# A change to a kernel

A Trainium2 kernel in raw Bass. Each change is traced through the code before it is run; then its result is given, and at the end why.

## The inputs

From the reference program:

~~~python
D_MODEL = 1024
BATCH = 1
SEQ = 512
DEPTH = 2
N_MIXERS = 2
EPS = 1e-6
SSM_EXPAND = 2
SSM_D_INNER = SSM_EXPAND * D_MODEL
SSM_HEAD_DIM = 64
SSM_HEADS = SSM_D_INNER // SSM_HEAD_DIM
SSM_GROUPS = 8
SSM_HEADS_PER_GROUP = SSM_HEADS // SSM_GROUPS
SSM_STATE = 128
SSM_CONV = 4
SSM_CHUNK = 128
SSM_BC_DIM = SSM_GROUPS * SSM_STATE
SSM_CONV_DIM = SSM_D_INNER + 2 * SSM_BC_DIM
SSM_IN_DIM = SSM_D_INNER + SSM_CONV_DIM + SSM_HEADS
ATT_HEAD_DIM = 64
ATT_Q_HEADS = D_MODEL // ATT_HEAD_DIM
ATT_KV_HEADS = 4
ATT_GQA = ATT_Q_HEADS // ATT_KV_HEADS
ATT_WIDTH = ATT_Q_HEADS * ATT_HEAD_DIM
ATT_KV_WIDTH = ATT_KV_HEADS * ATT_HEAD_DIM
ATT_IN_DIM = 2 * ATT_WIDTH + 2 * ATT_KV_WIDTH
WINDOW = 128
ATT_BLOCK = 128
ROPE_THETA = 500000.0
ROPE_DIM = ATT_HEAD_DIM // 4
N_SSM_LAYERS = (DEPTH + 1) // 2
N_ATT_LAYERS = DEPTH // 2
N_META = 16
BLOCK_Q = 128
ROPE_THETA_2 = 10000.0
RMS_EPS = 1e-6
DA_HEADS = 8
DA_HEAD_DIM = 64
DSA_HEADS = 16
DSA_HEAD_DIM = 64
IDX_HEADS = 8
def setup_inputs(seed=0):
    out = dict(first_inputs(seed))
    for name, value in second_inputs(seed + 1).items():
        if name != "x":
            out[name + "_2"] = value
    return out
def setup_inputs(seed=0):
    import zlib
    import numpy as np
    out = dict(_drawn_inputs(seed))
    spreads = {}
    factors = {'att_sinks': 5.256,
     'da_norm_2': 3.997,
     'da_lambda_q1_2': 8.0,
     'da_lambda_k1_2': 3.408,
     'da_lambda_q2_2': 2.951,
     'da_subln_2': 5.237,
     'dsa_norm_2': 6.074,
     'dsa_idx_k_norm_2': 8.0,
     'ffn_norm_2': 4.202,
     'ffn_conv_b_2': 4.296}
    for name, (base, spread) in spreads.items():
        noise = np.random.default_rng([zlib.crc32(name.encode()), seed]).standard_normal(out[name].shape)
        drawn = base * np.exp(spread * noise) if base else spread * noise
        out[name] = __import__('jax').numpy.asarray(drawn.astype(out[name].dtype))
    for name, factor in factors.items():
        out[name] = (out[name] * factor).astype(out[name].dtype)
    return out
~~~

## The kernel

This version passes the check below. Parts that the changes do not touch are left out, as marked.

~~~python
import concourse.bass as bass
from concourse import mybir
from contextlib import ExitStack
import numpy as np
F32 = mybir.dt.float32
F32R = mybir.dt.float32r
BF16 = mybir.dt.bfloat16
I32 = mybir.dt.int32
ACT = mybir.ActivationFunctionType
ALU = mybir.AluOpType
AX = mybir.AxisListType
P = 128
DM = 1024
KT = DM // P
SEQ = 512
META = 16
T2 = SEQ + META
HALF = T2 // 2
NEG = -1e30
# ... lines 20 to 22 left out
CHUNKS = SEQ // P
SSM_HEADS = 32
RPG = SSM_HEADS // GROUPS
KV = 4
FF = 2816
FT = FF // P
FK = FT // 2
TOPK = 128
TILES = [(a, min(P, T2 - a)) for a in range(0, T2, P)]
LAMBDA_INIT = 0.2
V_PRE, V_POST, V_GATE, V_CB = 0, 16, 32, 48
# ... lines 34 to 52 left out
    before = np.where(np.arange(P)[None] > np.arange(P)[:, None], 0, NEG).astype(np.float32)
# ... lines 54 to 63 left out
class Steps:
    def __init__(self, sem):
        self.sem, self.per, self.base, self.k = sem, 0, 0, 0
    def begin(self, i):
        self.base, self.k = i * self.per, 0
# ... lines 69 to 71 left out
    def settle(self, eng):
        eng.wait_ge(self.sem, self.base + self.k)
# ... lines 74 to 76 left out
class Stream:
    def __init__(self, iterations, units, kt, source, dmas=1):
        self.iterations, self.units, self.kt, self.source, self.dmas = iterations, units, kt, source, dmas
        self.depth = 3 if units % 3 == 0 else 2
        self.slots, self.pre = [2 * d * kt * P for d in range(self.depth)], 0
        assert iterations == 1 or units % self.depth == 0
# ... lines 83 to 87 left out
class Core:
    def __init__(self, nc, a, out, ctx):
        self.nc, self.a, self.out, self.ctx = nc, a, out, ctx
        sb = self.sb
        self.SLOTS = 6
        self.ring = sb("ring", [P, self.SLOTS * KT * P])
        self.parts = sb("parts", [P, self.SLOTS * KT * P], F32R)
# ... lines 95 to 99 left out
        self.ident, self.ones, self.tri = c[:, 0:P], c[:, P:2 * P], c[:, 2 * P:3 * P]
        self.rot1, self.rot2 = c[:, 3 * P:4 * P], c[:, 4 * P:5 * P]
        self.maskf = c[:, 5 * P:7 * P]
# ... lines 103 to 105 left out
        self.maskb = sb("maskb", [P, 2 * P], BF16)
# ... lines 107 to 112 left out
        self.dexp = sb("dexp", [P, 16])
        self.nsink = sb("nsink", [P, 16])
        self.wdt = sb("wdt", [P, KT, SSM_HEADS])
# ... lines 116 to 121 stand in the diff
        self.split = 0
        self.loads = [0] * self.SLOTS
        self.project_done, self.project_free, self.project_half = (self.sem("project_" + x) for x in ("done", "free", "half"))
        self.projected = self.halved = 0
        self.acc, self.sq, self.rstd = sb("norm_acc", [P, T2]), sb("norm_sq", [P, T2]), sb("norm_rstd", [P, T2])
        names = ("high", "low", "squared", "accumulated", "summed", "rstd_steps", "post_steps", "normalised")
        self.nsem = {x: self.sem("norm_" + x) for x in names}
        self.ncount = {x: 0 for x in names}
# ... lines 130 to 133 left out
    def sb(self, name, shape, dt=F32, ctx=None):
        return (ctx or self.ctx).enter_context(self.nc.sbuf_tensor(name, shape, dt))
    def sem(self, name):
        return self.ctx.enter_context(self.nc.semaphore(name))
    def col(self, c):
        return self.vec[:, c:c + 1] if isinstance(c, int) else self.vec[:, bass.ds(c, 1)]
    def slot(self, u, kt):
        return self.ring[:, u * kt * P:(u + 1) * kt * P]
    def part(self, st, u, low):
        at = st.slots[u % st.depth] + low * st.kt * P
        return self.parts[:, at:at + st.kt * P]
    def load(self, sp, st, i, u, refill=False):
        if refill:
            sp.wait_ge(self.w_low, st.first + st.units * (i - 1) + u + 1)
# ... lines 148 to 152 left out
        st.base = list(self.loads)
        st.first = self.split
# ... lines 155 to 157 left out
    def stream(self, sp, st, nxt):
# ... lines 159 to 162 left out
        if nxt is not None:
            for u in range(nxt.units):
                over = [x for x in range(st.units) if x == u or x * st.kt < (u + 1) * nxt.kt and u * nxt.kt < (x + 1) * st.kt]
                if over:
                    sp.wait_ge(self.w_low, st.first + st.units * (st.iterations - 1) + over[-1] + 1)
                self.load(sp, nxt, 0, u)
    def high(self, act, st, at):
        if at is None:
            return
        i, u = at
        act.wait_ge(self.loaded[u], st.base[u] + 16 * st.dmas * (i + 1))
        self.nc.scalar.activation(self.part(st, u, 0), self.slot(u, st.kt), ACT.Copy).then_inc(self.w_high, 1)
    def low(self, pool, st, at):
        if at is None:
            return
        i, u = at
        pool.wait_ge(self.w_high, st.first + st.units * i + u + 1)
        self.nc.gpsimd.tensor_tensor(self.part(st, u, 1), self.slot(u, st.kt), self.part(st, u, 0).bitcast(F32), ALU.subtract).then_inc(self.w_low, 1)
    def low_on_vector(self, dve, st, at):
        if at is None:
            return
        i, u = at
        dve.wait_ge(self.w_high, st.first + st.units * i + u + 1)
        self.nc.vector.tensor_tensor(self.part(st, u, 1), self.slot(u, st.kt), self.part(st, u, 0).bitcast(F32), ALU.subtract).then_inc(self.w_low, 1)
    def split_ready(self, pe, st, i, u):
        pe.wait_ge(self.w_low, st.first + st.units * i + u + 1)
# ... lines 189 to 195 left out
    def product(self, st, u, out, x, start=True, stop=True, before=None, tiles=None):
        hi, lo = self.part(st, u, 0), self.part(st, u, 1)
# ... lines 198 to 207 left out
class Spread:
    def __init__(self, k, kt, x, high, low):
        self.k, self.kt, self.x, self.high, self.low = k, kt, x, high, low
        self.base = dict(k.ncount)
        k.ncount["high"] += kt
        k.ncount["low"] += kt
    def act(self, act, f):
        k = self.k
        k.nc.scalar.activation(self.high(f), self.x(f), ACT.Copy).then_inc(k.nsem["high"], 1)
    def dve(self, dve, f):
        k = self.k
        dve.wait_ge(k.nsem["high"], self.base["high"] + f + 1)
        k.nc.vector.tensor_tensor(self.low(f), self.x(f), self.high(f).bitcast(F32), ALU.subtract).then_inc(k.nsem["low"], 1)
    def ready(self, pe, f):
        pe.wait_ge(self.k.nsem["low"], self.base["low"] + f + 1)
    def parts(self, c, n):
        return lambda f: (self.high(f)[:, c:c + n], self.low(f)[:, c:c + n])
def cols(w, r0, kt, c, n=P):
# ... lines 226 to 230 left out
def setup(k, first, tables):
    nc, a, ps = k.nc, k.a, k.ps
    with ExitStack() as ctx:
        def sb(n, s, d=F32):
            return k.sb(n, s, d, ctx)
# ... lines 236 to 246 left out
        def put(tile, r, src, n, w=P, c=0):
# ... lines 248 to 270 left out
        with nc.Block() as block:
            @block.sync
            def _(sp):
# ... lines 274 to 283 left out
            def _(pool):
# ... lines 285 to 291 left out
            def _(pe):
# ... lines 293 to 308 left out
            def _(act):
# ... lines 310 to 314 left out
            def _(dve):
                steps = Steps(k.sem("setup_steps"))
                def do(ins):
                    steps.mark(ins)
                    steps.settle(dve)
# ... lines 320 to 338 left out
class Tables:
    def __init__(self, k):
        self.k = k
        w = k.wide
        self.posi, self.ang, self.turns = w[:, 0, 0:SEQ].bitcast(I32), w[:, 1, 0:SEQ], w[:, 2, 0:SEQ]
        self.lam = w[:, 3, 0:256].rearrange("p (j d) -> p j d", j=4)
        self.lprod, self.lsum = w[:, 4, 0:128].rearrange("p (j d) -> p j d", j=2), w[:, 5, 0:2]
        self.s_small, self.s_v, self.s_a = k.sem("small_loaded"), k.sem("tables_vector"), k.sem("tables_scalar")
        self.steps = Steps(k.sem("table_steps"))
        k.tables_loaded = self.s_small
    def act(self, act):
        nc, k = self.k.nc, self.k
        act.wait_ge(self.s_v, 1)
        nc.scalar.activation(k.drow[:, 3, :], k.drow[:, 2, :], ACT.Exp).then_inc(self.s_a, 1)
        nc.scalar.activation(self.lsum, self.lsum, ACT.Exp).then_inc(self.s_a, 1)
        act.wait_ge(self.s_v, 3)
        nc.scalar.activation(k.sin1[:], self.ang, ACT.Sin).then_inc(self.s_a, 1)
        nc.scalar.activation(k.cos1[:], self.turns, ACT.Sin).then_inc(self.s_a, 1)
# ... lines 357 to 359 left out
        def do(ins):
            steps.mark(ins)
            steps.settle(dve)
# ... lines 363 to 388 left out
class Norm:
    def __init__(self, k, src, kt, T, gain, dst, post=None, parts=None):
        self.spread = Spread(k, kt, dst, *parts) if parts else None
        self.k, self.src, self.kt, self.T, self.gain, self.dst, self.post = k, src, kt, T, gain, dst, post
        self.base = dict(k.ncount)
        c = k.ncount
        c["summed"] += 1 + (kt if post else 0)
        c["rstd_steps"] += 4 if post else 2
        c["squared"] += kt if post else 0
        c["post_steps"] += 2 * kt if post else 0
        c["normalised"] += kt
# ... lines 400 to 402 left out
    def sum_over_partitions(self, T, bank, x, first=True, last=True):
# ... lines 404 to 407 left out
    def pe(self, pe):
        k, n, at = self.k, self.k.nsem, self.base
# ... lines 410 to 421 left out
        pe.wait_ge(self.k.nsem["normalised"], self.base["normalised"] + f + 1)
    def rms(self, act, j, T, bank, summed):
        nc, k, n, at = self.k.nc, self.k, self.k.nsem, self.base
        act.wait_ge(n["summed"], at["summed"] + summed)
        total = k.ps[:, bank, :] if T == SEQ else k.ps[:, bank:bank + 2, 0:HALF]
        nc.scalar.activation(self.view(k.sq, T), total, ACT.Ln, scale=1.0 / (self.kt * P), bias=k.eps[:]).then_inc(n["rstd_steps"], 1)
        act.wait_ge(n["rstd_steps"], at["rstd_steps"] + 2 * j + 1)
        nc.scalar.activation(k.rstd[:, 0:T], k.sq[:, 0:T], ACT.Exp, scale=-0.5).then_inc(n["rstd_steps"], 1)
    def act(self, act):
        nc, n, at = self.k.nc, self.k.nsem, self.base
        nc.scalar.preload_act_table_set("natural_log_exp_and_others")
        if not self.post:
            self.rms(act, 0, self.T, 6, 1)
            self.high(act)
            return
        self.rms(act, 0, SEQ, 5, 1)
        for f in range(self.kt):
            act.wait_ge(n["post_steps"], at["post_steps"] + 2 * f + 2)
            if f >= 4:
                act.wait_ge(n["summed"], at["summed"] + f - 2)
            nc.scalar.activation(self.post[4][:, f % 4, :], self.src(f), ACT.Square).then_inc(n["squared"], 1)
        self.rms(act, 1, self.T, 6, 1 + self.kt)
        self.high(act)
    def high(self, act):
        if self.spread:
            for f in range(self.kt):
                act.wait_ge(self.k.nsem["normalised"], self.base["normalised"] + f + 1)
                self.spread.act(act, f)
    def dve(self, dve):
        nc, k, n, at = self.k.nc, self.k, self.k.nsem, self.base
        dve.wait_ge(n["rstd_steps"], at["rstd_steps"] + 2)
        if self.post:
            y, gain, res, tmp, _ = self.post
            for f in range(self.kt):
                if f >= 2:
                    dve.wait_ge(n["post_steps"], at["post_steps"] + 2 * f - 2)
                nc.vector.scalar_tensor_tensor(tmp[:, f % 2, :], y(f), k.col(gain + f), k.rstd[:, 0:SEQ], ALU.mult, ALU.mult).then_inc(n["post_steps"], 1)
                dve.wait_ge(n["post_steps"], at["post_steps"] + 2 * f + 1)
                nc.vector.tensor_tensor(res(f), res(f), tmp[:, f % 2, :], ALU.add).then_inc(n["post_steps"], 1)
            dve.wait_ge(n["rstd_steps"], at["rstd_steps"] + 4)
        for f in range(self.kt):
            nc.vector.scalar_tensor_tensor(self.dst(f), self.src(f), k.col(self.gain + f), k.rstd[:, 0:self.T],
                                           ALU.mult, ALU.mult).then_inc(n["normalised"], 1)
            if self.spread and f:
                self.spread.dve(dve, f - 1)
        if self.spread:
            self.spread.dve(dve, self.kt - 1)
class StepSizes:
    def __init__(self, k, dts, ctx):
        self.k, self.dts = k, dts
        self.n = CHUNKS * SSM_HEADS
        self.raw, self.e, self.u, self.r, self.big = (
            k.sb("dt_" + x, [P, CHUNKS, SSM_HEADS], F32, ctx) for x in ("raw", "e", "u", "r", "big"))
        self.w_hi, self.w_lo = k.sb("dt_w_hi", [P, KT, SSM_HEADS], F32R, ctx), k.sb("dt_w_lo", [P, KT, SSM_HEADS], F32R, ctx)
        self.rows = k.sb("dt_rows", [SSM_HEADS, SEQ], F32, ctx)
        self.s_pe, self.s_act = k.sem("dt_products"), k.sem("dt_scalar")
        self.s_split, self.s_rows = k.sem("dt_split"), k.sem("dt_rows_stored")
        self.steps = Steps(k.sem("dt_steps"))
# ... lines 480 to 526 left out
        def do(ins):
            steps.mark(ins)
            steps.settle(dve)
# ... lines 530 to 555 left out
def ssm(k, st, nxt, pre, tables):
    nc, ps = k.nc, k.ps
    v = nc.vector
    with ExitStack() as ctx:
        def sb(n, s, d=F32):
            return k.sb("ssm_" + n, s, d, ctx)
# ... lines 562 to 567 left out
        scratch = nc.dram_tensor("prefix_rows", (SSM_HEADS, SEQ), F32, kind="Internal").ap()
        s_stored, s_bc = k.sem("ssm_prefix_stored"), [k.sem(f"ssm_prefix_loaded{c}") for c in range(CHUNKS)]
        hs, ht, yg = sb("state", [P, 2 * P]), sb("statet", [P, 2 * P]), sb("yg", [P, SEQ])
        sem = {x: k.sem("ssm_" + x) for x in (
            "lin_done", "lin_free", "tap", "conv", "silu", "group", "tr", "cb", "xt", "xd", "cbm", "seg", "m",
            "bt", "ebc", "dec", "cs", "y", "state", "gate")}
# ... lines 574 to 581 left out
        TR, CB, Y, S = ps[:, 2, :], ps[:, 3, :], (ps[:, 5, :], ps[:, 6, :]), ps[:, 7, :]
# ... lines 583 to 586 left out
        def gated(s, j):
            return k.wide[:, bass.ds(2 * s + j, 1), 0:SEQ].rearrange("p a t -> p (a t)")
        with nc.Block() as block:
            @block.sync
            def _(sp):
                def prefix(s, c, refill=True):
# ... lines 593 to 598 left out
                    src = scratch[bass.ds(RPG * s, RPG), c * P:(c + 1) * P].unsqueeze(0).to_broadcast([P, RPG, P])
# ... lines 600 to 617 left out
            def _(pe):
                def piece(i, p):
                    k.split_ready(pe, st, i, p)
                    wait(pe, sem["lin_free"], 6 * i + p - 1)
                    first = isinstance(i, int) and i == p == 0
# ... lines 623 to 673 left out
            def _(act):
# ... lines 675 to 746 left out
            def _(dve):
                def do(ins):
                    steps.mark(ins)
                    steps.settle(dve)
# ... lines 751 to 851 left out
class Deferred:
    def __init__(self, k, gain, st, s_free, freed, last, waiting, low_on_vector):
        self.norm = Norm(k, lambda f: k.res[:, f, :], KT, T2, gain, None)
        k.ncount["normalised"] -= KT
        self.k, self.gain, self.st, self.last, self.waiting = k, gain, st, last, waiting
        self.s_free, self.freed, self.low_on_vector = s_free, freed, low_on_vector
        self.spread = Spread(k, KT, None, lambda f: k.h_parts[:, f, :], lambda f: k.h_parts[:, KT + f, :])
    def high(self, act, f):
        k = self.k
        k.nc.scalar.activation(self.spread.high(f), k.res[:, f, :], ACT.Copy, scale=k.col(self.gain + f)).then_inc(k.nsem["high"], 1)
    def low(self, dve, f):
        k, s = self.k, self.spread
        dve.wait_ge(k.nsem["high"], s.base["high"] + f + 1)
        k.nc.vector.scalar_tensor_tensor(s.low(f), k.res[:, f, :], k.col(self.gain + f), s.high(f).bitcast(F32),
                                         ALU.mult, ALU.subtract).then_inc(k.nsem["low"], 1)
    def square(self, act, f):
        k = self.k
        k.nc.scalar.activation(k.sq[:], k.res[:, f, :], ACT.Square).then_inc(k.nsem["squared"], 1)
    def add(self, dve, f):
        k, n, at = self.k, self.k.nsem, self.norm.base
        dve.wait_ge(n["squared"], at["squared"] - KT + f + 1)
        k.nc.vector.tensor_tensor(k.acc[:], k.acc[:], k.sq[:], ALU.add).then_inc(n["accumulated"], 1)
        dve.wait_ge(n["accumulated"], at["accumulated"] - KT + f + 1)
    def act(self, act):
        k, st = self.k, self.st
        act.wait_ge(self.s_free, self.freed)
        self.high(act, KT - 1)
        self.square(act, KT - 1)
        for u in range(st.pre, st.depth):
            k.high(act, st, (0, u))
        k.nc.scalar.preload_act_table_set("natural_log_exp_and_others")
        self.norm.rms(act, 0, T2, 6, 1)
    def dve(self, dve):
        k, st = self.k, self.st
        self.last(dve)
        self.low(dve, KT - 1)
        self.add(dve, KT - 1)
        for u in range(st.pre, st.depth if self.low_on_vector else 0):
# ... lines 890 to 895 stand in the diff
def project(k, name, st, nxt, ksplit, x, parts, T, store, stored, pre=None, given=None, gain=None, low_on_vector=True):
    nc, ps = k.nc, k.ps
    hs = halves(T)
# ... lines 899 to 904 left out
    n = k.nsem
    spread = given.spread if given else pre.spread if pre else Spread(k, st.kt * ksplit, x, *parts)
# ... lines 907 to 914 left out
    after = None if gain is None else Deferred(k, gain, nxt, s_free, per * st.iterations + b_done, lambda dve: take(dve, st.iterations - 1, tiles - 1),
                                               nxt.pre, low_on_vector)
    with nc.Block() as block:
        @block.sync
        def _(sp):
            k.stream(sp, st, nxt)
        @block.tensor
        def _(pe):
            def step(i):
                for u in range(st.units):
                    tile, part = divmod(u, ksplit)
                    k.split_ready(pe, st, i, u)
                    for b, (c, w) in enumerate(hs):
# ... lines 928 to 930 left out
                        first = isinstance(i, int) and tile == b == 0
# ... lines 932 to 944 left out
        def _(act):
            def step(i):
                for u in range(st.units):
# ... lines 948 to 959 left out
                    if part == ksplit - 1:
# ... lines 961 to 963 left out
                        else:
                            nc.scalar.activation(k.sq[:, 0:T], stored(tiles * i + tile), ACT.Square).then_inc(n["squared"], 1)
# ... lines 966 to 984 left out
        def _(dve):
# ... lines 986 to 1027 left out
def swa(k, st, nxt, pre):
    nc, ps = k.nc, k.ps
    v = nc.vector
    with ExitStack() as ctx:
        def sb(n, s, d=F32):
            return k.sb("swa_" + n, s, d, ctx)
        raw, rop = sb("raw", [P, 3, SEQ]), sb("roped", [P, 3, SEQ])
# ... lines 1035 to 1039 left out
        sem = {x: k.sem("swa_" + x) for x in (
            "lin_done", "lin_free", "rot", "rope", "vtr", "v", "s", "masked", "nm", "es", "pn", "t", "pt", "pv", "out")}
        steps = Steps(k.sem("swa_steps"))
        S = ps[:, 2:4, :].rearrange("p b (x j) -> p (b x) j", x=2)
# ... lines 1044 to 1048 left out
        with nc.Block() as block:
            @block.sync
            def _(sp):
                k.stream(sp, st, nxt)
            @block.tensor
            def _(pe):
                def piece(i, q):
                    k.split_ready(pe, st, i, q)
                    wait(pe, sem["lin_free"], 6 * i + q - 1)
                    first = isinstance(i, int) and i == q == 0
# ... lines 1059 to 1129 left out
            def _(act):
                def evict(i, q):
                    act.wait_ge(sem["lin_done"], 6 * i + q + 1)
                    k.high(act, st, st.after(i, q, st.depth))
                    src = ps[:, q % 2, :]
# ... lines 1135 to 1180 left out
            def _(dve):
                def do(ins):
                    steps.mark(ins)
                    steps.settle(dve)
                def step(s):
# ... lines 1186 to 1222 left out
                    for j in range(2):
                        v.tensor_tensor(k.wide[:, bass.ds(2 * s + j, 1), 0:SEQ].rearrange("p a t -> p (a t)"), O[j],
                                        gate[:, bass.ds(2 * s + j, 1), :].rearrange("p a t -> p (a t)"), ALU.mult).then_inc(sem["out"], 1)
# ... lines 1226 to 1233 left out
def pairs(k, name, st, nxt, diff, pre=None, mb=None, vall=None, head=None):
    sync_first, pool_first, pe_first, act_first, dve_first = head or (lambda engine: None,) * 5
    nc, ps = k.nc, k.ps
# ... lines 1237 to 1243 left out
    else:
        parts = [(j // 2, halved[j % 2]) for j in range(8)]
        slots = [parts[0:2]] + [parts[j:j + 1] for j in range(2, 8)]
    with ExitStack() as ctx:
        def sb(n, s, d=F32):
            return k.sb(f"{name}_{n}", s, d, ctx)
        raw = k.wide[:, 8:10, :] if diff else k.wide[:, 20:22, :]
        rop, t1, t2 = k.wide[:, 10:12, :], k.wide[:, 12:14, :], k.wide[:, 14, :]
# ... lines 1252 to 1256 left out
        osq, lnv, rstd = (k.wide[:, j, :] for j in range(19, 22)) if diff else (None,) * 3
        def head(s):
            return k.wide[:, bass.ds(s, 1), :].rearrange("p a t -> p (a t)")
        sem = {x: k.sem(f"{name}_{x}") for x in (
# ... lines 1261 to 1264 left out
        S = ps[:, 2:6, :].rearrange("p (c x) j -> p c (x j)", c=2)
# ... lines 1266 to 1268 left out
        def mask(n):
            c, nq = TILES[n]
            return sheet[0:nq, SEQ - c:SEQ + nq] if diff else mb[0:nq, n, 0:c + nq]
        O = ps[:, 7, :] if diff else ps[:, 3, P:3 * P]
        def blocks(n):
            return [(b, *TILES[b]) for b in range(n + 1)]
        with nc.Block() as block:
            @block.sync
            def _(sp):
                sync_first(sp)
# ... lines 1279 to 1288 stand in the diff
                def piece(i, q, tiles):
                    u, b = divmod(q, 2)
# ... lines 1291 to 1293 left out
                    first = pre and isinstance(i, int) and i == q == 0
                    m = k.product(st, u, ps[:, b, 0:HALF], k.hx(b * HALF, HALF), before=(lambda f: pre.ready(pe, f)) if first else None, tiles=tiles)
# ... lines 1296 to 1312 left out
                def scores(s, n):
                    c, nq = TILES[n]
                    N = c + nq
# ... lines 1316 to 1330 left out
                def trans(s, n):
                    _, nq = TILES[n]
                    if n == 0:
                        pe.wait_ge(sem["v"], s + 1)
                        if diff:
                            wait(pe, sem["rstd"], 3 * s - 2)
# ... lines 1337 to 1345 left out
                def pv(s, n):
                    _, nq = TILES[n]
# ... lines 1348 to 1418 left out
            def _(act):
# ... lines 1420 to 1448 left out
                def store_pt(s, n):
                    _, nq = TILES[n]
# ... lines 1451 to 1468 left out
                    nc.scalar.activation(both(lnv), ps[:, 6:8, 0:HALF], ACT.Copy).then_inc(sem["rstd"], 1)
                def rms(s):
                    act.wait_ge(sem["rstd"], 3 * s + 1)
                    nc.scalar.activation(lnv, lnv, ACT.Ln, scale=1.0 / P, bias=k.eps[:]).then_inc(sem["rstd"], 1)
                    act.wait_ge(sem["rstd"], 3 * s + 2)
                    wait(act, sem["out"], s)
                    nc.scalar.activation(rstd, lnv, ACT.Exp, scale=-0.5).then_inc(sem["rstd"], 1)
# ... lines 1476 to 1526 left out
            def _(dve):
                dve_first(dve)
                def do(ins):
                    steps.mark(ins)
                    steps.settle(dve)
                def head_norm(s):
                    dve.wait_ge(sem["rstd"], 3 * s + 3)
                    v.scalar_tensor_tensor(head(s), head(s), k.sub8[:], rstd,
                                           ALU.mult, ALU.mult).then_inc(sem["out"], 1)
                def step(s, norm=True):
# ... lines 1537 to 1541 left out
                    for q in range(2):
                        dve.wait_ge(sem["rot"], 2 * s + q + 1)
                        do(v.tensor_tensor(both(t2), ps[:, 4 - 2 * q:6 - 2 * q, 0:HALF], both(sin), ALU.mult))
                        v.tensor_tensor(rop[:, q, :], t1[:, q, :], t2, ALU.add).then_inc(sem["rope"], 1)
                        dve.wait_ge(sem["rope"], 2 * s + q + 1)
                    if not diff:
                        k.low_on_vector(dve, st, st.after(s, 1, st.depth))
                    for n, (c, nq) in enumerate(TILES):
                        N = c + nq
# ... lines 1551 to 1556 stand in the diff
                            dve.wait_ge(sem["masked"], 10 * s + 2 * n + j + 1)
                            v.tensor_scalar(nm[0:nq, x:x + 1], mx[0:nq, x:x + 1], -0.125, None, ALU.mult).then_inc(sem["nm"], 1)
                        if not diff and n == 2:
                            k.low_on_vector(dve, st, st.after(s + 1, 0, st.depth))
                        for j, x in enumerate(MAPS):
# ... lines 1562 to 1565 left out
                            if not diff:
# ... lines 1567 to 1575 left out
                        if diff and n in (1, 3, 4):
                            k.low_on_vector(dve, st, st.after(s + 1, n // 2, st.depth))
                    steps.end()
                if diff:
                    v.memset(sheet[:, 0:SEQ], 0.0).then_inc(sem["sheet"], 1)
                    v.tensor_copy(sheet[:, SEQ:SEQ + P], k.maskb[:, P:2 * P]).then_inc(sem["sheet"], 1)
                    dve.wait_ge(sem["sheet"], 2)
                for u in range(st.depth if diff else 0):
                    k.low_on_vector(dve, st, (0, u))
                if pre:
# ... lines 1586 to 1591 stand in the diff
                    step(s)
                step(NI - 2)
                step(NI - 1)
                if diff:
                    head_norm(NI - 2), head_norm(NI - 1)
def index(k, st, vst, nxt, pre, mb, vall, ctx):
    nc, ps, a = k.nc, k.ps, k.a
    v = nc.vector
    NH = 8
    def sb(n, s, d=F32):
# ... lines 1602 to 1611 stand in the diff
    vT = k.wide[:, 18:20, :]
    values_after = [None, [0, 1], [2, 3], [4, 5], [6, 7]]
    steps = Steps(k.sem("idx_steps"))
    order = [0, 4, 1, 2, 3, 5]
    def sync_program(sp):
        k.stream(sp, st, vst)
        k.stream(sp, vst, nxt)
    def pool_program(pool):
# ... lines 1620 to 1625 stand in the diff
                pe.wait_ge(s_kn, 1)
            else:
                pe.wait_ge(s_free, 2 * order.index(j) + 2)
# ... lines 1629 to 1632 left out
        for j in range(st.units):
            k.split_ready(pe, st, 0, j)
            for b in range(2):
                wait(pe, s_free, 2 * j + b - 1)
                k.product(st, j, ps[:, b, 0:HALF], k.hx(b * HALF, HALF), before=(lambda f: pre.spread.ready(pe, f)) if j == b == 0 else None).then_inc(s_done, 1)
                if j == b == 0:
                    pre.norm.pe(pe)
            if j == 3:
                for t, (c, n) in enumerate(TILES):
                    m = nc.tensor.transpose(ps[0:n, 6 + t // 4, (t % 4) * P:(t % 4 + 1) * P], k.rstd[:, c:c + n], k.ident)
# ... lines 1643 to 1647 left out
                m.then_inc(s_ss, 1)
            if j >= 2:
                rotate(j - 2)
# ... lines 1651 to 1658 stand in the diff
            k.split_ready(pe, vst, *divmod(j, 4))
            for b in range(2):
                wait(pe, s_vfree, 2 * j + b - 1)
                k.product(vst, j % 4, ps[:, 4 + b, 0:HALF], k.hx(b * HALF, HALF)).then_inc(s_vdone, 1)
        def values_transposed(j):
            pe.wait_ge(s_vfree, 2 * j + 2)
            wait(pe, s_vout, j)
            for t, (c, n) in enumerate(TILES):
# ... lines 1667 to 1682 stand in the diff
                scores(n + 1)
            if n == 1:
                pe.wait_ge(s_acc, 1)
# ... lines 1686 to 1690 left out
        pe.wait_ge(s_rel, 4 * NH)
        pe.wait_ge(s_vout, 8)
    def act_program(act):
        pre.act(act)
        for j, u in enumerate(order):
            if u in (4, 5):
                act.wait_ge(s_done, 2 * j + 2)
            for b in range(2 if u < 4 else 0):
                act.wait_ge(s_done, 2 * j + b + 1)
                wait(act, s_free, 2 * j)
                nc.scalar.activation(raw[:, u, b * HALF:(b + 1) * HALF], ps[:, b, 0:HALF], ACT.Copy).then_inc(s_free, 1)
# ... lines 1702 to 1708 left out
            if j == 3:
                act.wait_ge(s_rtok, 1)
                nc.scalar.activation(rtok[:, 0:4], ps[:, 6, :].rearrange("p (t x) -> p t x", t=4)[:, :, 0], ACT.Copy)
                nc.scalar.activation(rtok[0:META, 4:5], ps[0:META, 7, 0:1], ACT.Copy).then_inc(s_rtok, 1)
            if j == 2:
                act.wait_ge(s_ss, 1)
                nc.scalar.activation(both(lnv), ps[:, 4:6, 0:HALF], ACT.Ln, scale=1.0 / P, bias=k.eps[:]).then_inc(s_r, 1)
                act.wait_ge(s_r, 1)
                nc.scalar.activation(rstd, lnv, ACT.Exp, scale=-0.5).then_inc(s_r, 1)
        act.wait_ge(s_rtok, 2)
        def store_values(j):
            act.wait_ge(s_vtr, j + 1)
            for t in range(4):
# ... lines 1722 to 1735 stand in the diff
                relus(n + 1)
            for j in values_after[n]:
                for b in range(2):
                    act.wait_ge(s_vdone, 2 * j + b + 1)
                    wait(act, s_vtr, j - 1)
                    nc.scalar.activation(vT[:, j % 2, b * HALF:(b + 1) * HALF], ps[:, 4 + b, 0:HALF], ACT.Copy).then_inc(s_vfree, 1)
                if j + 2 < 8:
                    k.high(act, vst, divmod(j + 2, 4))
# ... lines 1744 to 1747 left out
    def dve_program(dve):
        def do(ins):
# ... lines 1750 to 1755 stand in the diff
                dve.wait_ge(s_free, 2 * j)
                dve.wait_ge(s_done, 2 * j + b + 1)
                v.tensor_tensor(dst[:, b * HALF:(b + 1) * HALF], ps[:, b, 0:HALF], k.rstd[:, b * HALF:(b + 1) * HALF], ALU.mult).then_inc(s_free, 1)
        do(v.tensor_tensor(rcos[:], k.cos2, k.rstd[:], ALU.mult))
        evict(raw[:, 4, :], 1)
        do(v.tensor_tensor(rsin[:], k.sin2, k.rstd[:], ALU.mult))
        for j, u in enumerate([0, 1, 2, 3, 4]):
            if u == 4:
                dve.wait_ge(s_r, 2)
                v.scalar_tensor_tensor(raw[:, 4, :], raw[:, 4, :], k.col(V_IDX), rstd, ALU.mult, ALU.mult).then_inc(s_kn, 1)
# ... lines 1766 to 1770 left out
            do(v.tensor_tensor(both(t2), ps[:, 2:4, 0:HALF], both(k.sin2 if u == 4 else rsin[:]), ALU.mult))
            v.tensor_tensor(rop[:, u, :], t1, t2, ALU.add).then_inc(s_rope, 1)
# ... lines 1773 to 1801 stand in the diff
    w0, w2 = (2 + 2 * l) * P, (3 + 2 * l) * P
    KEPT = FT - 4
# ... lines 1804 to 1809 left out
    first, s_mid = k.up_sem["zero"], k.up_sem["conv_middle"]
# ... lines 1811 to 1813 left out
    spread = Spread(k, FT, lambda f: tile(k.wide, f), lambda f: tile(hidden, f), lambda f: tile(k.wide_parts, f))
    def tap(act, i, x):
        t = 2 * i + x // 2 + FT * (x % 2)
        act.wait_ge(s_free, 8 * (i + past) + 2 * x + 2)
        nc.scalar.activation(cc[:, x, :], u[:, x, 0:T2], ACT.Identity, scale=k.col(w0 + t), bias=k.col(w2 + 2 * FT + t)).then_inc(s_tap, 1)
# ... lines 1819 to 1821 left out
    def high(act, i, y):
        act.wait_ge(s_out, 2 * (i + past) + y + 1)
        spread.act(act, 2 * i + y)
# ... lines 1825 to 1829 left out
    def conv(dve, i, x):
# ... lines 1831 to 1834 left out
        v.scalar_tensor_tensor(acc, u[:, x, 1:1 + T2], k.col(w0 + 2 * FT + t), acc, ALU.mult, ALU.add).then_inc(s_mid, 1)
        dve.wait_ge(s_mid, 4 * (i + past) + x + 1)
        v.scalar_tensor_tensor(acc, u[:, x, 2:2 + T2], k.col(w2 + t), acc, ALU.mult, ALU.add).then_inc(s_conv, 1)
# ... lines 1838 to 1841 left out
    with nc.Block() as block:
        @block.sync
        def _(sp):
            k.stream(sp, st, nxt)
        @block.tensor
        def _(pe):
            def step(i):
                for x in range(4):
                    k.split_ready(pe, st, i, x)
                    for b in range(2):
                        wait(pe, s_free, 8 * (i + past) + 2 * x + b - 3)
                        head = isinstance(i, int) and x == b == 0
                        k.product(st, x, ps[:, 2 + (2 * x + b) % 4, 0:HALF], k.hx(b * HALF, HALF),
                                  before=(lambda f: pre.spread.ready(pe, f)) if head else None).then_inc(s_done, 1)
# ... lines 1856 to 1861 left out
        def _(act):
# ... lines 1863 to 1888 left out
        def _(dve):
# ... lines 1890 to 1938 left out
def finish(k, pre):
    nc, ps = k.nc, k.ps
    with ExitStack() as ctx:
        o = k.sb("out_tok", [P, 4, DM], F32, ctx)
        s_t, s_c, s_out = k.sem("fin_transposed"), k.sem("fin_copied"), k.sem("out_stored")
        with nc.Block() as block:
            @block.tensor
            def _(pe):
# ... lines 1947 to 1956 left out
            def _(act):
# ... lines 1958 to 1962 left out
            def _(dve):
                pre.dve(dve)
            @block.sync
            def _(sp):
# ... lines 1967 to 1970 left out
def build(nc, a, out, probe=None, dump=None):
    with ExitStack() as ctx:
# ... lines 1973 to 1975 left out
        def one(w, kt, col, row=lambda i, u: 0):
# ... lines 1977 to 1979 left out
        def split(w, kt, n=1):
# ... lines 1981 to 1999 left out
        S = {
# ... lines 2001 to 2020 left out
        following = {n: (S[names[j + 1]] if j + 1 < len(names) else None) for j, n in enumerate(names)}
# ... lines 2022 to 2025 left out
        def done(x):
# ... lines 2027 to 2029 left out
            with nc.Block() as block:
                @block.sync
                def _(sp):
# ... lines 2033 to 2039 left out
        def r1(f):
            return k.res[:, f, META:T2]
        def wide1(f):
# ... lines 2043 to 2045 left out
        def r2(f):
            return k.res[:, f, :]
        def wide2(f):
# ... lines 2049 to 2054 stand in the diff
            return k.res[:, bass.ds(t, 1), :].rearrange("p a t -> p (a t)")
        def to_res(t, c, n, src):
            dst = k.res[:, bass.ds(t, 1), c:c + n].rearrange("p a t -> p (a t)")
            return v.tensor_tensor(dst, src, dst, ALU.add)
        tables = Tables(k)
        setup(k, S["ssm"], tables)
        parts1 = lambda f: k.h_parts[:, f, 0:SEQ], lambda f: k.h_parts[:, KT + f, 0:SEQ]
        parts2 = lambda f: k.h_parts[:, f, :], lambda f: k.h_parts[:, KT + f, :]
        wide_low1, wide_low2 = lambda f: k.wide_parts[:, f, 0:SEQ], lambda f: k.wide_parts[:, f, :]
# ... lines 2064 to 2071 stand in the diff
        buffers = k.wide[:, 4:6, 0:SEQ], k.wide[:, 0:4, :]
        pairs(k, "da", S["da"], following["da"], True,
              Norm(k, r2, KT, T2, V_DA, h2, post=(y1, V_POST + 8, r1, *buffers), parts=parts2))
        with ExitStack() as own:
            da_high = k.sb("da_high", [P, KT, T2], F32R, own)
            normed = project(k, "da_out", S["da_out"], following["da_out"], 1, wide2, (lambda f: da_high[:, f, :], wide_low2), T2, to_res, res_tile, gain=V_FFN)
        if done("da"):
            return
        def ffn(l, normed, gain=None):
# ... lines 2081 to 2087 left out
        with ExitStack() as own:
            mb = k.sb("mb", [P, 5, T2], BF16, own)
# ... lines 2090 to 2115 left out
~~~

## The check

Each version is built for the chip and then run in the instruction-level simulator with its race detector on. The run must end, and the outputs must be finite and agree with the reference within bounds. A version can fail by a data race, a semaphore race, a deadlock, NaN or inf, wrong values, a read of memory that it has not written, or a refusal by the build. The simulator fills memory that was never written with NaN and refuses most reads of bytes that still belong to an earlier tile.

## Change 1, to the kernel above

~~~diff
--- before.py
+++ after.py
@@ -116,6 +116,7 @@
         self.ps = ctx.enter_context(nc.psum_tensor("ps", [P, 8, 512], F32))
         self.loaded = [self.sem(f"weights_loaded{s}") for s in range(self.SLOTS)]
         self.granted = self.sem("refills_granted")
+        self.mask_moved = self.sem("mask_moved")
         self.passed = self.sem("waits_passed")
         self.up_sem = {x: self.sem("up_" + x) for x in ("done", "free", "tap", "conv", "silu", "out", "zero", "conv_middle")}
         self.w_high, self.w_low = self.sem("weights_high"), self.sem("weights_low")
@@ -890,6 +891,30 @@
             k.low_on_vector(dve, st, (0, u))
     def rstd_ready(self, dve):
         dve.wait_ge(self.k.nsem["rstd_steps"], self.norm.base["rstd_steps"] + 2)
+class Scaled:
+    def __init__(self, k, norm, st, high, low):
+        k.ncount["normalised"] -= norm.kt
+        self.k, self.norm, self.st = k, norm, st
+        self.spread = Spread(k, norm.kt, None, high, low)
+    def act(self, act):
+        k, norm = self.k, self.norm
+        for u in range(self.st.depth):
+            k.high(act, self.st, (0, u))
+            if u == 0:
+                k.nc.scalar.preload_act_table_set("natural_log_exp_and_others")
+        for f in range(norm.kt):
+            k.nc.scalar.activation(self.spread.high(f), norm.src(f), ACT.Copy, scale=k.col(norm.gain + f)).then_inc(k.nsem["high"], 1)
+            if f == 3:
+                norm.rms(act, 0, norm.T, 6, 1)
+    def dve(self, dve):
+        k, s, norm = self.k, self.spread, self.norm
+        for u in range(self.st.depth):
+            k.low_on_vector(dve, self.st, (0, u))
+        for f in range(norm.kt):
+            dve.wait_ge(k.nsem["high"], s.base["high"] + f + 1)
+            k.nc.vector.scalar_tensor_tensor(s.low(f), norm.src(f), k.col(norm.gain + f), s.high(f).bitcast(F32),
+                                             ALU.mult, ALU.subtract).then_inc(k.nsem["low"], 1)
+        dve.wait_ge(k.nsem["rstd_steps"], norm.base["rstd_steps"] + 2)
 class Pending:
     def __init__(self, spread, act, dve):
         self.spread, self.act, self.dve = spread, act, dve
@@ -1279,10 +1304,14 @@
                 k.stream(sp, st, nxt)
             @block.gpsimd
             def _(pool):
-                pool_first(pool)
                 if not diff:
-                    for at in ((0, 0), (0, 1), (1, 0)):
-                        k.low(pool, st, at)
+                    first, move = pool_first
+                    first(pool)
+                    for m in range(1, 4):
+                        move(pool, m)
+                    for u in range(2):
+                        k.low(pool, st, (0, u))
+                    move(pool, 4)
             @block.tensor
             def _(pe):
                 pe_first(pe)
@@ -1551,6 +1580,8 @@
                         dve.wait_ge(sem["s"], 5 * s + n + 1)
                         wait(dve, sem["pn"], 5 * s + n)
                         dve.sem_inc(k.passed, 1)
+                        if not diff and n == 1 and isinstance(s, int) and s == 0:
+                            dve.wait_ge(k.mask_moved, 16 * 7)
                         for j, x in enumerate(MAPS):
                             v.tensor_tensor_reduce(p[0:nq, x, 0:N], S[0:nq, x, 0:N], mask(n), 1.0, -3e38, ALU.add, ALU.max,
                                                    accum_out=mx[0:nq, x:x + 1]).then_inc(sem["masked"], 1)
@@ -1586,6 +1617,8 @@
                     pre.dve(dve)
                 for u in range(st.units if diff else 0):
                     k.low_on_vector(dve, st, st.after(0, u, st.depth))
+                if not diff:
+                    k.low_on_vector(dve, st, (1, 0))
                 step(0, norm=False)
                 step(1, norm=False)
                 with dve.Fori(2, NI - 2) as s:
@@ -1602,10 +1635,12 @@
         return k.sb("idx_" + n, s, d, ctx)
     rop, raw, t1, t2 = k.wide[:, 0:5, :], k.wide[:, 5:10, :], k.wide[:, 10, :], k.wide[:, 11, :]
     wiT, wi = k.wide[:, 16, :], sb("wi", [P, 5, NH])
+    kept = sb("kept", [P, CHUNKS, SEQ], BF16)
     kn, lnv, rstd = (k.wide[:, j, :] for j in (12, 13, 14))
     rel, sc, m8 = k.wide[:, 5:5 + NH, :], k.wide[:, 15, :], sb("m8", [P, 8])
     s_done, s_free, s_wip, s_sq, s_ss, s_r, s_kn, s_rot, s_rope, s_s, s_rel, s_acc, s_ones = (k.sem("idx_" + x) for x in (
         "lin_done", "lin_free", "wi_product", "squares", "summed", "rstd", "kn", "rot", "rope", "scores", "relu", "acc", "m"))
+    s_kept, s_moved = k.sem("idx_kept"), k.mask_moved
     s_rtok = k.sem("idx_rstd_by_token")
     rcos, rsin, rtok = k.rcos, k.rsin, k.rtok
     s_vdone, s_vfree, s_vtr, s_vout = (k.sem("values_" + x) for x in ("lin_done", "lin_free", "transposed", "stored"))
@@ -1620,6 +1655,12 @@
         for u in range(st.pre, st.units):
             k.low(pool, st, (0, u))
         k.low_all(pool, vst)
+    def move(pool, m):
+        pool.wait_ge(s_kept, m)
+        if m > 1:
+            w = min(P * m, SEQ) - META
+            pool.dma_start(mb[META:P, m - 1, META:META + w], kept[0:P - META, m - 1, 0:w]).then_inc(s_moved, 16)
+        pool.dma_start(mb[0:META, m, META:META + P * m], kept[P - META:P, m - 1, 0:P * m]).then_inc(s_moved, 16)
     def pe_program(pe):
         def rotate(j):
             if j == 4:
@@ -1651,8 +1692,8 @@
         rotate(4)
         pe.wait_ge(s_rtok, 2)
         pe.wait_ge(s_free, 2 * st.units)
-        for t, (c, n) in enumerate(TILES):
-            m = nc.tensor.transpose(ps[0:n, 6 + t // 4, (t % 4) * P:(t % 4 + 1) * P], wiT[:, c:c + n], k.ident)
+        for t in range(1, 5):
+            m = nc.tensor.transpose(ps[:, 6, (t - 1) * P:t * P], wiT[:, META + (t - 1) * P:META + t * P], k.ident)
         m.then_inc(s_wip, 1)
         pe.wait_ge(s_rope, 5)
         def values(j):
@@ -1667,16 +1708,12 @@
                 m = nc.tensor.transpose(ps[0:n, 6 + t // 4, (t % 4) * P:(t % 4 + 1) * P], vT[:, j % 2, c:c + n], k.ident)
             m.then_inc(s_vtr, 1)
         def scores(n):
-            c, nq = TILES[n]
-            N = c + nq
+            c = META + P * (n - 1)
             for x in range(NH):
                 q = NH * (n - 1) + x
                 h = slice(64 * (x % 2), 64 * (x % 2) + 64)
                 wait(pe, s_rel, q - 1)
-                for lo, hi in ((0, min(N, 512)), (512, N)):
-                    if lo < hi:
-                        m = nc.tensor.matmul(ps[0:nq, 2 * (q % 2) + lo // 512, 0:hi - lo], rop[h, x // 2, c:N], rop[h, 4, lo:hi], start=True, stop=True)
-                m.then_inc(s_s, 1)
+                nc.tensor.matmul(ps[:, 2 + q % 2, 0:P * n], rop[h, x // 2, c:c + P], rop[h, 4, META:META + P * n], start=True, stop=True).then_inc(s_s, 1)
         scores(1)
         for n in range(1, 5):
             if n < 4:
@@ -1722,14 +1759,11 @@
                 nc.scalar.activation(vall[:, j, t, :], ps[:, 6, t * P:(t + 1) * P], ACT.Copy, scale=rtok[:, t:t + 1])
             nc.scalar.activation(vall[0:META, j, 4, :], ps[0:META, 7, 0:P], ACT.Copy, scale=rtok[0:META, 4:5]).then_inc(s_vout, 1)
         def relus(n):
-            c, nq = TILES[n]
-            N = c + nq
             for x in range(NH):
                 q = NH * (n - 1) + x
                 act.wait_ge(s_s, q + 1)
                 wait(act, s_acc, q - NH + 1)
-                flat = ps[0:nq, 2 * (q % 2):2 * (q % 2) + 2, :].rearrange("p b j -> p (b j)")
-                nc.scalar.activation(rel[0:nq, x, 0:N], flat[:, 0:N], ACT.Relu, scale=0.125).then_inc(s_rel, 1)
+                nc.scalar.activation(rel[:, x, 0:P * n], ps[:, 2 + q % 2, 0:P * n], ACT.Relu, scale=0.125).then_inc(s_rel, 1)
         relus(1)
         for n in range(1, 5):
             if n < 4:
@@ -1750,6 +1784,9 @@
             steps.mark(ins)
             steps.settle(dve)
         pre.dve(dve)
+        do(v.memset(mb[:], NEG))
+        do(v.memset(mb[:, 1:5, 0:META], 0.0))
+        do(v.tensor_copy(mb[:, 0, 0:P], k.maskb[:, P:2 * P]))
         pre.rstd_ready(dve)
         def evict(dst, j):
             for b in range(2):
@@ -1773,29 +1810,28 @@
             dve.wait_ge(s_rope, j + 1)
         evict(wiT, 5)
         dve.wait_ge(s_wip, 1)
-        for t, (c, n) in list(enumerate(TILES))[1:]:
-            do(v.tensor_scalar(wi[0:n, t, :], ps[0:n, 6 + t // 4, (t % 4) * P:(t % 4) * P + NH], float(NH ** -0.5), None, ALU.mult))
-        do(v.tensor_copy(mb[:, 0, 0:P], k.maskb[:, P:2 * P]))
+        for t in range(1, 5):
+            do(v.tensor_scalar(wi[:, t, :], ps[:, 6, (t - 1) * P:(t - 1) * P + NH], float(NH ** -0.5), None, ALU.mult))
         for n in range(1, 5):
-            c, nq = TILES[n]
-            N = c + nq
+            N = P * n
+            row = sc[:, 0:N]
             for x in range(NH):
                 q = NH * (n - 1) + x
                 dve.wait_ge(s_rel, q + 1)
-                w = wi[0:nq, n, x:x + 1]
+                w = wi[:, n, x:x + 1]
                 if x == 0:
-                    v.tensor_scalar(sc[0:nq, 0:N], rel[0:nq, x, 0:N], w, None, ALU.mult).then_inc(s_acc, 1)
+                    v.tensor_scalar(row, rel[:, x, 0:N], w, None, ALU.mult).then_inc(s_acc, 1)
                 else:
-                    v.scalar_tensor_tensor(sc[0:nq, 0:N], rel[0:nq, x, 0:N], w, sc[0:nq, 0:N], ALU.mult, ALU.add).then_inc(s_acc, 1)
+                    v.scalar_tensor_tensor(row, rel[:, x, 0:N], w, row, ALU.mult, ALU.add).then_inc(s_acc, 1)
                 dve.wait_ge(s_acc, q + 1)
-            do(v.memset(sc[0:nq, 0:META], 1e30))
-            do(v.scalar_tensor_tensor(sc[0:nq, c:N], k.maskf[0:nq, P:P + nq], 1e8, sc[0:nq, c:N], ALU.mult, ALU.add))
-            for _ in range(TOPK // 8):
-                do(v.max(m8[0:nq, :], sc[0:nq, 0:N]))
-                do(v.match_replace(sc[0:nq, 0:N], m8[0:nq, :], sc[0:nq, 0:N], -3e38))
-            do(v.tensor_scalar(mb[0:nq, n, 0:N], sc[0:nq, 0:N], -2e38, NEG, ALU.is_gt, ALU.mult))
+            do(v.scalar_tensor_tensor(sc[:, N - P:N], k.maskf[:, P:2 * P], 1e8, sc[:, N - P:N], ALU.mult, ALU.add))
+            for _ in range((TOPK - META) // 8):
+                do(v.max(m8[:], row))
+                do(v.match_replace(row, m8[:], row, -3e38))
+            v.tensor_scalar(kept[:, n - 1, 0:N], row, -2e38, NEG, ALU.is_gt, ALU.mult).then_inc(s_kept, 1)
+            dve.wait_ge(s_kept, n)
         steps.end()
-    return sync_program, pool_program, pe_program, act_program, dve_program
+    return sync_program, (pool_program, move), pe_program, act_program, dve_program
 def ffn_up(k, name, l, st, nxt, pre, ctx):
     nc, ps = k.nc, k.ps
     v = nc.vector
@@ -2049,6 +2085,8 @@
             return k.wide[:, f, :]
         def to_y(t, c, n, src):
             return v.tensor_copy(k.h[:, bass.ds(t, 1), c:c + n].rearrange("p a t -> p (a t)"), src)
+        def to_y_scaled(t, c, n, src):
+            return v.tensor_tensor(k.h[:, bass.ds(t, 1), c:c + n].rearrange("p a t -> p (a t)"), src, k.rstd[:, c:c + n], ALU.mult)
         def y_tile(t):
             return k.h[:, bass.ds(t, 1), 0:SEQ].rearrange("p a t -> p (a t)")
         def res_tile(t):
@@ -2064,8 +2102,9 @@
         ssm(k, S["ssm"], following["ssm"], Norm(k, r1, KT, SEQ, V_PRE, h1, parts=parts1), tables)
         with ExitStack() as own:
             gated = k.sb("gated_high", [P, 2 * KT, SEQ], F32R, own)
-            project(k, "ssm_out", S["ssm_out"], following["ssm_out"], 2, None, None, SEQ, to_y, y_tile,
-                    Norm(k, wide1, 2 * KT, SEQ, V_GATE, wide1, parts=(lambda f: gated[:, f, :], wide_low1)))
+            norm = Norm(k, wide1, 2 * KT, SEQ, V_GATE, None)
+            project(k, "ssm_out", S["ssm_out"], following["ssm_out"], 2, None, None, SEQ, to_y_scaled, y_tile,
+                    norm, Scaled(k, norm, S["ssm_out"], lambda f: gated[:, f, :], wide_low1))
         buffers = k.wide[:, 20:22, 0:SEQ], k.wide[:, 16:20, 0:SEQ]
         swa(k, S["swa"], following["swa"], Norm(k, r1, KT, SEQ, V_PRE + 8, h1, post=(y1, V_POST, r1, *buffers), parts=parts1))
         project(k, "swa_out", S["swa_out"], following["swa_out"], 1, wide1, (parts1[1], wide_low1), SEQ, to_y, y_tile)
~~~

### Trace

1. Hunks in order.
- Global semaphore `mask_moved`.
- Class `Scaled`: raw highs and lows times gain, rms at f == 3 from bank 6, semaphores high, low, rstd_steps, w_high, w_low.
- `pairs` pool: four moves around two lows.
- `pairs` vector: wait of 112 on `mask_moved` at s = 0, n = 1; low of (1, 0) moves from pool to vector.
- `index`: `kept` [128, 4, 512] bf16, `s_kept`, `move`, wi transposes into bank 6, scores in banks 2 and 3, relus and accumulation over 128 rows, 14 rounds of top-8, mask set up by memset.
- Return tuple carries `(pool_program, move)`.
- `to_y_scaled` and a new call for ssm_out.

2. `Scaled` counts. `Norm(..., None)` has no post and no parts. It adds 1 to summed, 2 to rstd_steps and 16 to normalised; `Scaled` takes the 16 back, and nobody increments normalised here. `Spread(k, norm.kt, None, high, low)` adds 16 to high and low; act gives 16 highs and dve 16 lows. `rms(act, 0, 512, 6, 1)` gives two rstd_steps, and the vector waits for base + 2. The counts agree.

3. Can act stop at f == 3? It waits for summed, which needs `norm.pe(pe)`. The first product needs f = 0..7. If the sum stood after that product, act and pe would wait on each other. The project lines that place it are left out. The old call made its highs from normalised data, so its sum had to precede every product. The printed lines show no cycle. How project chooses between `given.act` and `pre.act` is also left out; the printed `spread = given.spread if given else ...` gives `given` precedence for the spread.

4. Mathematics and operands of ssm_out. The output is W(gain·x), multiplied on eviction by `k.rstd[:, c:c + n]`. rstd is one value per token, equal on all partitions after the sum with ones, so it commutes with W. The vector reads one PSUM input and one SBUF input, which is legal. rstd is written by act before the final wait in `Scaled.dve`. Weight highs for (0, u) go through act and lows through vector, each low behind w_high.

5. Score geometry. Block n has query columns c = 16 + 128(n−1) to c + 127 and keys 16 to 15 + 128n. For n = 4, c = 400 and c + 128 = 528 = T2. The output is at most 512 fp32, one bank. The diagonal block is the last 128 columns of the row, `sc[:, N - P:N]`, aligned with the queries. The meta columns used to be forced to 1e30 and took 16 of 128 places; now 112 = 14·8 places are chosen from the rest.

6. Does block 1 choose future keys for early rows? Row r has r + 1 legal keys. Rows below 111 would pick masked ones and `kept` would hold 0 there. `move(pool, 1)` skips the first DMA and copies only rows 112..127, which have at least 113 legal keys. Tile 0 uses `k.maskb` alone. For m > 1 every row has at least 129 legal keys. The selection is right.

7. Move indices. m = 2: rows 0..111 go to tile 1 rows 16..127, w = 240, columns 16..255, and tile 1 reads N = 256. Rows 112..127 go to tile 2 rows 0..15, columns 16..271; columns 272..383 stay NEG, and those keys are future. m = 4: w = 496, tile 3 columns 16..511; tile 4 rows 0..15, columns 16..527. Tile 1 rows 0..15 come from m = 1, columns 16..143, rest NEG. Columns 0..15 are 0 in tiles 1..4. Every byte read was set by memset or by a move. Source and destination are both bf16, so no cast arises.

8. Order of the mask. The memsets and the copy use `do`, which settles, before `s_kept` reaches 1, so each DMA is behind them. DMAs: 1 + 2 + 2 + 2 = 7, and the wait is 16·7 = 112. The Trainium skill warns on DMA completion that partial totals prove nothing when DMAs share a semaphore; only the full total is used. Tile 0 is read before that wait at n = 0, and no move writes tile 0. Later s follow in vector order. `kept[:, n-1]` slices are disjoint, and row is rewritten only after `dve.wait_ge(s_kept, n)`.

9. PSUM. scores q uses bank 2 + q % 2 and waits for s_rel ≥ q − 1, so q = 2 waits for the relu of q = 0 to leave bank 2. Rotations used banks 2 and 3; `pe.wait_ge(s_rope, 5)` closes that reuse. Values write banks 4 and 5. wi is in bank 6: t = 4 writes columns 384..511 and the vector reads 384..391. Could transposed values hit bank 6 while wi is read? `pe.wait_ge(s_acc, 1)` at n == 1 comes after all wi reads. rel[x] reuse: act waits s_acc ≥ q − 7, so q = 8 waits for the read of q = 0.

10. Pool waits. Pool does moves 1..3, lows (0,0) and (0,1), then move 4. `s_kept` depends on index work alone, which does not need dsa lows. pe gets w_low after kept 3. The vector ends index, then waits for w_high of (1,0), which needs unit 0's product and act's high. Neither is printed as needing vector `step(0)`; the evictions on act are left out. No cycle is visible.

11. w_low with two writers: can vector's increment for (1,0) satisfy pe's wait of first + 2 before pool's (0,1)? The chain runs pool low (0,0), product of unit 0, act high (1,0), vector low. It does not pass through pool's (0,1) in the printed lines. The act lines that place the high of (1,0) are left out, and so is the refill grant. In time, pool issues (0,1) directly behind (0,0), while the vector must finish block 4's 14 rounds, then a product and a refill. The suspicion remains open, though not shown to fail. The memory written is part slot 0, whose previous reader was unit 0's product.

12. Dispatch and space. With diff, head is None, so `pool_first` is a lambda not called, harmless; without it the tuple unpacks. `kept` adds 4096 bytes per partition and `own` already holds mb; the total cannot be formed.

13. Weighing. Mask geometry, counts and banks close. The residual risks are the mixed w_low increments of step 11, project's unseen choice between `pre` and `given`, and space. The riskiest new access is the vector read of mb moved by DMA, closed by `dve.wait_ge(k.mask_moved, 16 * 7)`. The forecast is a pass, with a semaphore race as the leading alternative.

Verdict before the run: it passes the check (chance of passing: 66 in 100).

### Result

The version failed with a semaphore race.

~~~text
SemaphoreRace: DVE (I-13221) increments semaphore 118:weights_low from 204 to 205 and is not ordered after SP (I-10462)'s wait for it >= 204, which can be met by Pool (I-10524) (incremented it to 204) and also by this update: on hardware the wait may pass after either.
~~~

## Trying a fix

Step 11 found this fault. Pool's `(0, 1)` low raises `weights_low` to 204, the vector's `(1, 0)` low to 205, likely with `st.first` 202. SP's wait for 204 counts the pool's increment, behind which nothing puts the vector's. The vector must first wait for the pool's.

~~~diff
--- before.py
+++ after.py
@@ -1619,4 +1619,5 @@
                     k.low_on_vector(dve, st, st.after(0, u, st.depth))
                 if not diff:
+                    dve.wait_ge(k.w_low, st.first + 2)
                     k.low_on_vector(dve, st, (1, 0))
                 step(0, norm=False)
~~~

The wait puts the increment to 205 after the pool's to 204, so it is ordered after every increment that SP's or the tensor engine's wait for 204 counts. The pool reaches `(0, 1)` after moves 1 to 3, which need only `s_kept` of 3, already given by the vector in `index`, so no cycle is visible. The main risk is a second fault behind the first: a later order of `passed` or refills, space, or values. Chance of passing: 80 in 100.

The patched version passed the check.

The run confirms that the added wait on `w_low` removes the race and brings no other fault that the check sees; the patched version was not run on a chip. The patch cures the fault and keeps the low of (1, 0) on the vector engine. It gives up one overlap: the vector can no longer start that low, or `step(0, norm=False)` behind it, before the pool's low of (0, 1) is done. The value of `st.first` is inferred, as the try says. Pool's low of (0, 1) also waits for act's high of (0, 1), whose line is left out; that the added wait closes no cycle is borne out by the run alone.

## Why change 1 failed

The message reports a breach of this rule: for a wait for at least a count, an increment that the wait did not count, and by which the wait can also be met in place of one that it counted, must be ordered after the wait or after the increments that it counted. Before the change one in-order Pool queue gave that order. Had the vector's increment come before Pool's second, SP could have overwritten ring slot 1 while Pool still had to read it. Act's placement of that high is left out; harm on a chip is possible, not run.

The trace in hindsight. Step 11 reached the right pair of writers but tested it only against pe's wait. It then left the suspicion open but discounted it because "pool issues (0,1) directly behind (0,0)", which is likely timing and not an order.

The waiter that decides was printed in `load`: `sp.wait_ge(self.w_low, st.first + st.units * (i - 1) + u + 1)`. With two units, i = 1 and u = 1 give first + 2. Of the printed waits, the load of (1, 0) sits behind first + 1 alone. The chain that step 11 wrote, from low (0, 0) to the vector low, therefore passes neither this wait nor Pool's (0, 1).

Step 13 weighed that open race below a pass, although step 11 had found no line that closed it, and called the vector's read of `mb` the riskiest access, although a wait for the full 112 stood before it. Step 10 asked only whether the waits could cycle. The vector low of (1, 1) in `step` differs: its load is gated by this very wait for first + 2. The mask geometry and the count of seven DMAs in steps 5 to 8 stand; the patched version passes with them unchanged.

To carry over. When one increment of a shared counting semaphore moves to another engine, take every wait on that semaphore that does not count the moved increment, the DMA refill waits included, and look for a chain that puts the moved increment behind either the increments that each wait counts or the wait itself; likely timing closes nothing.
